# Reordering the ACT and DVE start-up sequences of the MLP up-projection where it overlaps the tail of the output projection

A Trainium2 kernel in raw Bass, reviewed for correctness before it was run.

## The reference

~~~python
import math
import jax, jax.numpy as jnp
from jax import lax
import numpy as np
D_MODEL = 1024
BATCH = 1
SEQ = 1024
DEPTH = 1
DEC_BATCH = 8
DEC_SEQ = 4
PAST_LEN = 4096
PAGE_SIZE = 128
MIX_ATTN = D_MODEL // 2
N_HEADS = 8
HEAD_DIM = MIX_ATTN // N_HEADS
N_KV_HEADS = 2
GROUP = N_HEADS // N_KV_HEADS
CONV_CH = D_MODEL - MIX_ATTN
CONV_W = 31
CMP_BLOCK = 32
CMP_STRIDE = 16
CMP_HID = 2 * HEAD_DIM
SLC_BLOCK = 64
TOP_K = 16
WINDOW = 512
Q_BLOCK = 128
D_FF = 4 * D_MODEL
PLE_DIM = 256
Q_COLS = N_HEADS * HEAD_DIM
KV_COLS = 2 * N_KV_HEADS * HEAD_DIM
GATE_COLS = 3 * N_HEADS
CONV_COLS = 2 * CONV_CH
N_IN = Q_COLS + 3 * KV_COLS + GATE_COLS + CONV_COLS
EPS = 1e-6
NEG = -1e30
FORCE_BONUS = 1e4
kernel_name = "nsa_conformer_parallel_heads_step"
F32 = jnp.float32
def rmsnorm(x, g):
    xf = x.astype(F32)
    y = xf * lax.rsqrt(jnp.mean(xf * xf, -1, keepdims=True) + EPS)
    return (y * g.astype(F32)).astype(x.dtype)
def layernorm(x, g, b):
    xf = x.astype(F32)
    mu = jnp.mean(xf, -1, keepdims=True)
    xc = xf - mu
    y = xc * lax.rsqrt(jnp.mean(xc * xc, -1, keepdims=True) + EPS)
    return (y * g.astype(F32) + b.astype(F32)).astype(x.dtype)
def alibi_slopes():
    s = 2.0 ** (-8.0 * np.arange(1, N_HEADS + 1) / N_HEADS)
    return jnp.asarray(s, F32).reshape(N_KV_HEADS, GROUP)
def masked_softmax(s, mask):
    s = jnp.where(mask, s, NEG)
    e = jnp.where(mask, jnp.exp(s - jnp.max(s, -1, keepdims=True)), 0.0)
    return e / jnp.maximum(jnp.sum(e, -1, keepdims=True), 1e-30)
def compress(kv, w1, w2, pe):
    B, T = kv.shape[:2]
    n_chunk = T // CMP_STRIDE
    c = kv[:, :n_chunk * CMP_STRIDE].reshape(B, n_chunk, CMP_STRIDE, 2, N_KV_HEADS, HEAD_DIM).astype(F32)
    lo = jnp.einsum('bnjchd,cjde->bnche', c, w1[:, :CMP_STRIDE])
    hi = jnp.einsum('bnjchd,cjde->bnche', c, w1[:, CMP_STRIDE:])
    pe_term = jnp.einsum('cjd,cjde->ce', pe, w1)
    pre = lo[:, :-1] + hi[:, 1:] + pe_term[:, None, :]
    return jnp.einsum('bnche,ced->bnchd', jax.nn.gelu(pre), w2).astype(F32)
def nsa_core(q, qpos, gates, cmp_kv, fetch, n_sel, win_kv, win_pos):
    B, Tq = q.shape[:2]
    slopes = alibi_slopes()[:, :, None, None]
    qg = q.reshape(B, Tq, N_KV_HEADS, GROUP, HEAD_DIM).astype(F32) * (HEAD_DIM ** -0.5)
    n_cmp = cmp_kv.shape[1]
    cmp_end = jnp.arange(n_cmp) * CMP_STRIDE + (CMP_BLOCK - 1)
    d_c = qpos[:, None] - cmp_end[None, :]
    s = jnp.einsum('btkgd,bnkd->bkgtn', qg, cmp_kv[:, :, 0]) - slopes * d_c.astype(F32)
    p_cmp = masked_softmax(s, d_c >= 0)
    o_cmp = jnp.einsum('bkgtn,bnkd->btkgd', p_cmp, cmp_kv[:, :, 1])
    ci = jnp.arange(n_cmp)[:, None] * CMP_STRIDE
    sj = jnp.arange(n_sel)[None, :] * SLC_BLOCK
    cover = ((ci + CMP_BLOCK > sj) & (ci < sj + SLC_BLOCK)).astype(F32)
    imp = jnp.einsum('bkgtn,nj->bktj', p_cmp, cover)
    jj = jnp.arange(n_sel)[None, :]
    cur = (qpos // SLC_BLOCK)[:, None]
    forced = (jj == 0) | (jj == cur) | (jj == cur - 1)
    score = jnp.where(jj * SLC_BLOCK <= qpos[:, None], imp, -1.0) + jnp.where(forced, FORCE_BONUS, 0.0)
    _, idx = lax.top_k(score, min(TOP_K, n_sel))
    sel = fetch(idx)
    kpos = idx[..., None] * SLC_BLOCK + jnp.arange(SLC_BLOCK)
    d_s = (qpos[:, None, None] - kpos).reshape(B, N_KV_HEADS, 1, Tq, -1)
    ksel = sel[..., 0, :].reshape(B, N_KV_HEADS, Tq, -1, HEAD_DIM).astype(F32)
    vsel = sel[..., 1, :].reshape(B, N_KV_HEADS, Tq, -1, HEAD_DIM).astype(F32)
    s = jnp.einsum('btkgd,bktmd->bkgtm', qg, ksel) - slopes * d_s.astype(F32)
    p = masked_softmax(s, d_s >= 0)
    o_slc = jnp.einsum('bkgtm,bktmd->btkgd', p, vsel)
    d_w = qpos[:, None] - win_pos[None, :]
    mask_w = (d_w >= 0) & (d_w < WINDOW) & (win_pos[None, :] >= 0)
    s = jnp.einsum('btkgd,bskd->bkgts', qg, win_kv[:, :, 0].astype(F32)) - slopes * d_w.astype(F32)
    p = masked_softmax(s, mask_w)
    o_win = jnp.einsum('bkgts,bskd->btkgd', p, win_kv[:, :, 1].astype(F32))
    g = gates.reshape(B, Tq, 3, N_KV_HEADS, GROUP, 1)
    o = g[:, :, 0] * o_cmp + g[:, :, 1] * o_slc + g[:, :, 2] * o_win
    return o.reshape(B, Tq, MIX_ATTN).astype(q.dtype)
def mixer_inputs(x, g, w_in):
    B, T = x.shape[:2]
    proj = rmsnorm(x, g) @ w_in
    cuts = [int(c) for c in np.cumsum([Q_COLS, KV_COLS, KV_COLS, KV_COLS, GATE_COLS])]
    q, kc, ks, kw, gt, cv = jnp.split(proj, cuts, axis=-1)
    kv = lambda a: a.reshape(B, T, 2, N_KV_HEADS, HEAD_DIM)
    gates = jax.nn.sigmoid(gt.astype(F32)).reshape(B, T, 3, N_HEADS)
    a, b = jnp.split(cv, 2, axis=-1)
    u = a * jax.nn.sigmoid(b)
    return q.reshape(B, T, N_HEADS, HEAD_DIM), kv(kc), kv(ks), kv(kw), gates, u
def conv_tail(hist, conv_w, conv_b, ln_g, ln_b):
    y = lax.conv_general_dilated(hist, conv_w[:, None, :].astype(hist.dtype), (1,), 'VALID',
                                 dimension_numbers=('NWC', 'WIO', 'NWC'),
                                 feature_group_count=CONV_CH) + conv_b
    y = layernorm(y, ln_g, ln_b)
    return y * jax.nn.sigmoid(y)
def layer_tail(x, mix, w_out, g_mlp, w_up, w_down, g_ple, w_ple, w_ple_gate, p):
    x = x + mix @ w_out
    x = x + jnp.square(jax.nn.relu(rmsnorm(x, g_mlp) @ w_up)) @ w_down
    x = x + (p @ w_ple) * jax.nn.sigmoid(rmsnorm(x, g_ple) @ w_ple_gate)
    return x
def nsa_prompt(q, kv_cmp, kv_slc, kv_win, gates, w1, w2, pe):
    B, T = q.shape[:2]
    cmp = compress(kv_cmp, w1, w2, pe)
    n_sel = T // SLC_BLOCK
    blocks = kv_slc.reshape(B, n_sel, SLC_BLOCK, 2, N_KV_HEADS, HEAD_DIM)
    bi = jnp.arange(B)[:, None, None, None]
    hi = jnp.arange(N_KV_HEADS)[None, :, None, None]
    fetch = lambda idx: blocks[bi, idx, :, :, hi, :]
    win_pad = jnp.pad(kv_win, ((0, 0), (WINDOW, 0), (0, 0), (0, 0), (0, 0)))
    def q_block(qs):
        qpos = qs + jnp.arange(Q_BLOCK)
        return nsa_core(lax.dynamic_slice_in_dim(q, qs, Q_BLOCK, 1), qpos,
                        lax.dynamic_slice_in_dim(gates, qs, Q_BLOCK, 1), cmp, fetch, n_sel,
                        lax.dynamic_slice_in_dim(win_pad, qs, WINDOW + Q_BLOCK, 1),
                        qs - WINDOW + jnp.arange(WINDOW + Q_BLOCK))
    out = lax.map(q_block, jnp.arange(T // Q_BLOCK, dtype=jnp.int32) * Q_BLOCK)
    return out.transpose(1, 0, 2, 3).reshape(B, T, MIX_ATTN)
def nsa_sample(q, kv_cmp, kv_slc, kv_win, gates, cache_cmp, cache_slc, cache_win, page_table, w1, w2, pe):
    DB, Tq = q.shape[:2]
    n_pages = page_table.shape[1]
    past_len = n_pages * PAGE_SIZE
    past_cmp = cache_cmp[page_table].reshape(DB, past_len, 2, N_KV_HEADS, HEAD_DIM)
    cmp = compress(jnp.concatenate([past_cmp, kv_cmp.astype(past_cmp.dtype)], 1), w1, w2, pe)
    nb_past = past_len // SLC_BLOCK
    nb_new = -(-Tq // SLC_BLOCK)
    n_sel = nb_past + nb_new
    bpp = PAGE_SIZE // SLC_BLOCK
    pool = cache_slc.reshape(-1, bpp, SLC_BLOCK, 2, N_KV_HEADS, HEAD_DIM)
    new_blocks = jnp.pad(kv_slc, ((0, 0), (0, nb_new * SLC_BLOCK - Tq), (0, 0), (0, 0), (0, 0)))
    new_blocks = new_blocks.reshape(DB, nb_new, SLC_BLOCK, 2, N_KV_HEADS, HEAD_DIM)
    bi = jnp.arange(DB)[:, None, None, None]
    hi = jnp.arange(N_KV_HEADS)[None, :, None, None]
    def fetch(idx):
        pj = jnp.minimum(idx, nb_past - 1)
        page = page_table[bi, pj // bpp]
        past = pool[page, pj % bpp, :, :, hi, :]
        new = new_blocks[bi, jnp.clip(idx - nb_past, 0, nb_new - 1), :, :, hi, :]
        return jnp.where((idx < nb_past)[..., None, None, None], past, new.astype(past.dtype))
    win_buf = cache_win.shape[1]
    win_all = jnp.concatenate([cache_win, kv_win.astype(cache_win.dtype)], 1)
    win_pos = past_len - win_buf + jnp.arange(win_buf + Tq)
    qpos = past_len + jnp.arange(Tq)
    out = nsa_core(q, qpos, gates, cmp, fetch, n_sel, win_all, win_pos)
    return out, win_all[:, -win_buf:]
def setup_inputs(seed: int = 0) -> dict:
    key = jax.random.key(seed)
    ks = jax.random.split(key, 32)
    nrm = lambda k, shape, scale: jax.random.normal(k, shape, F32) * scale
    n_pages = PAST_LEN // PAGE_SIZE
    used = DEC_BATCH * n_pages
    n_pool = used + max(1, used // 4)
    win_buf = min(WINDOW, PAST_LEN)
    page_table = jax.random.permutation(ks[0], n_pool)[:used].reshape(DEC_BATCH, n_pages).astype(jnp.int32)
    return {
        "x_prompt": nrm(ks[1], (BATCH, SEQ, D_MODEL), 1.0),
        "x_sample": nrm(ks[2], (DEC_BATCH, DEC_SEQ, D_MODEL), 1.0),
        "p_prompt": nrm(ks[3], (DEPTH, BATCH, SEQ, PLE_DIM), 1.0),
        "p_sample": nrm(ks[4], (DEPTH, DEC_BATCH, DEC_SEQ, PLE_DIM), 1.0),
        "cache_cmp_kv": nrm(ks[5], (DEPTH, n_pool, PAGE_SIZE, 2, N_KV_HEADS, HEAD_DIM), 1.0),
        "cache_slc_kv": nrm(ks[6], (DEPTH, n_pool, PAGE_SIZE, 2, N_KV_HEADS, HEAD_DIM), 1.0),
        "cache_win_kv": nrm(ks[7], (DEPTH, DEC_BATCH, win_buf, 2, N_KV_HEADS, HEAD_DIM), 1.0),
        "state_conv": nrm(ks[8], (DEPTH, DEC_BATCH, CONV_W - 1, CONV_CH), 0.5),
        "page_table": page_table,
        "g_attn": 1.0 + nrm(ks[9], (DEPTH, D_MODEL), 0.05),
        "w_in": nrm(ks[10], (DEPTH, D_MODEL, N_IN), D_MODEL ** -0.5),
        "w_cmp1": nrm(ks[11], (DEPTH, 2, CMP_BLOCK, HEAD_DIM, CMP_HID), (CMP_BLOCK * HEAD_DIM) ** -0.5),
        "w_cmp2": nrm(ks[12], (DEPTH, 2, CMP_HID, HEAD_DIM), CMP_HID ** -0.5),
        "pe_cmp": nrm(ks[13], (DEPTH, 2, CMP_BLOCK, HEAD_DIM), 0.1),
        "conv_w": nrm(ks[14], (DEPTH, CONV_W, CONV_CH), CONV_W ** -0.5),
        "conv_b": nrm(ks[15], (DEPTH, CONV_CH), 0.01),
        "ln_conv_g": 1.0 + nrm(ks[16], (DEPTH, CONV_CH), 0.05),
        "ln_conv_b": nrm(ks[17], (DEPTH, CONV_CH), 0.01),
        "w_out": nrm(ks[18], (DEPTH, D_MODEL, D_MODEL), D_MODEL ** -0.5),
        "g_mlp": 1.0 + nrm(ks[19], (DEPTH, D_MODEL), 0.05),
        "w_up": nrm(ks[20], (DEPTH, D_MODEL, D_FF), D_MODEL ** -0.5),
        "w_down": nrm(ks[21], (DEPTH, D_FF, D_MODEL), D_FF ** -0.5),
        "g_ple": 1.0 + nrm(ks[22], (DEPTH, D_MODEL), 0.05),
        "w_ple": nrm(ks[23], (DEPTH, PLE_DIM, D_MODEL), PLE_DIM ** -0.5),
        "w_ple_gate": nrm(ks[24], (DEPTH, D_MODEL, D_MODEL), D_MODEL ** -0.5),
        "g_final": 1.0 + nrm(ks[25], (D_MODEL,), 0.05),
    }
def reference(x_prompt, x_sample, p_prompt, p_sample, cache_cmp_kv, cache_slc_kv, cache_win_kv,
              state_conv, page_table, g_attn, w_in, w_cmp1, w_cmp2, pe_cmp, conv_w, conv_b,
              ln_conv_g, ln_conv_b, w_out, g_mlp, w_up, w_down, g_ple, w_ple, w_ple_gate, g_final):
    win_buf = cache_win_kv.shape[2]
    xp, xs = x_prompt, x_sample
    pc, psl, pw, pcv, sc, ssl, sw, scv = [], [], [], [], [], [], [], []
    for i in range(DEPTH):
        q, kc, ksl, kw, gt, u = mixer_inputs(xp, g_attn[i], w_in[i])
        attn = nsa_prompt(q, kc, ksl, kw, gt, w_cmp1[i], w_cmp2[i], pe_cmp[i])
        hist = jnp.pad(u, ((0, 0), (CONV_W - 1, 0), (0, 0)))
        conv = conv_tail(hist, conv_w[i], conv_b[i], ln_conv_g[i], ln_conv_b[i])
        xp = layer_tail(xp, jnp.concatenate([attn, conv], -1), w_out[i], g_mlp[i], w_up[i], w_down[i],
                        g_ple[i], w_ple[i], w_ple_gate[i], p_prompt[i])
        pc.append(kc)
        psl.append(ksl)
        pw.append(jnp.pad(kw, ((0, 0), (win_buf, 0), (0, 0), (0, 0), (0, 0)))[:, -win_buf:])
        pcv.append(hist[:, -(CONV_W - 1):])
        q, kc, ksl, kw, gt, u = mixer_inputs(xs, g_attn[i], w_in[i])
        attn, new_win = nsa_sample(q, kc, ksl, kw, gt, cache_cmp_kv[i], cache_slc_kv[i], cache_win_kv[i],
                                   page_table, w_cmp1[i], w_cmp2[i], pe_cmp[i])
        hist = jnp.concatenate([state_conv[i].astype(u.dtype), u], 1)
        conv = conv_tail(hist, conv_w[i], conv_b[i], ln_conv_g[i], ln_conv_b[i])
        xs = layer_tail(xs, jnp.concatenate([attn, conv], -1), w_out[i], g_mlp[i], w_up[i], w_down[i],
                        g_ple[i], w_ple[i], w_ple_gate[i], p_sample[i])
        sc.append(kc)
        ssl.append(ksl)
        sw.append(new_win)
        scv.append(hist[:, -(CONV_W - 1):])
    y_prompt = rmsnorm(xp, g_final)
    y_sample = rmsnorm(xs, g_final)
    return (y_prompt, y_sample, jnp.stack(pc), jnp.stack(psl), jnp.stack(pw), jnp.stack(pcv),
            jnp.stack(sc), jnp.stack(ssl), jnp.stack(sw), jnp.stack(scv))
_drawn_inputs = setup_inputs
def setup_inputs(seed=0):
    import zlib
    import numpy as np
    out = dict(_drawn_inputs(seed))
    spreads = {}
    factors = {'pe_cmp': 3.042, 'conv_b': 7.129, 'ln_conv_b': 8.0, 'g_ple': 22.639}
    for name, (base, spread) in spreads.items():
        noise = np.random.default_rng([zlib.crc32(name.encode()), seed]).standard_normal(out[name].shape)
        drawn = base * np.exp(spread * noise) if base else spread * noise
        out[name] = __import__('jax').numpy.asarray(drawn.astype(out[name].dtype))
    for name, factor in factors.items():
        out[name] = (out[name] * factor).astype(out[name].dtype)
    return out
~~~

## The kernel before

This version passed the check below.

Parts that the change does not touch are left out, as marked.

~~~python
from contextlib import ExitStack
import concourse.bass as bass
from concourse import mybir
ALU = mybir.AluOpType
ACT = mybir.ActivationFunctionType
AX_X = mybir.AxisListType.X
F32 = mybir.dt.float32
F32R = mybir.dt.float32r
I32 = mybir.dt.int32
ds = bass.ds
P = 128
D = 1024
KT = D // P
T = 1024
QB = T // P
B, NEW = 8, 4
SR = B * NEW
R = T + SR
NCH = 3
CH = R // NCH
PAST, PAGE = 4096, 128
NPG = PAST // PAGE
N_POOL = 320
H, KVH, G, DH = 8, 2, 4, 64
PAIRS = H // KVH
KVC = 2 * KVH * DH
C, CW = 512, 31
CT = C // P
HIST = CW - 1
STRIDE, CBLK = 16, 32
NCS = PAST // STRIDE - 1
NCP = T // STRIDE - 1
SELB = 64
NSEL = PAST // SELB + 1
WIN = 512
FF = 4 * D
PLE = 256
EPS = 1e-6
NEG = -1e30
GRP, ROWS = 4, 32
QSCALE = DH ** -0.5
COL_KV = H * DH
COL_GATE = COL_KV + 3 * KVC
COL_CONV = COL_GATE + 3 * H
# ... lines 45 to 47 left out
class Chip:
# ... lines 49 to 54 left out
    def sem(self, name):
        s = self.nc.alloc_semaphore(name=name)
# ... lines 57 to 66 left out
XT_OFF = 0
RSTD_OFF = 33 * K1
KCS_OFF = RSTD_OFF + 4352
VCS_OFF = KCS_OFF + 8 * K1
SMALL_OFF = VCS_OFF + 8 * K1
AREA = 58 * K1
# ... lines 73 to 162 left out
PROJ_OFF = AREA
U_OFF = PROJ_OFF + 42240
US_OFF = U_OFF + 17376
A_OFF = AREA + 64000
W1_OFF = A_OFF + 2 * 33792
WRAW_OFF = W1_OFF + 16 * K1
REST_OFF = WRAW_OFF + 4096
LATE_OFF = AREA + 149504
VW, VS, VC, KC, KS, KW = range(4, 10)
TILES = [("b", 0), ("a", 0), ("kv", KC), ("b", 1), ("a", 1), ("kv", VC), ("b", 2), ("a", 2), ("kv", VS), ("b", 3), ("a", 3), ("kv", VW),
         ("kv", KS), ("kv", KW), ("q", 0), ("q", 1), ("q", 2), ("q", 3), ("gate", 0)]
KV_COLUMNS = {KC: 0, VC: 1, KS: 2, VS: 3, KW: 4, VW: 5}
NT = len(TILES)
NR = QB + 1
X_BATCHES = ((0, 1, 2), (3, 4, 5), (6, 7, 8))
X_KEPT_ORDER = (0, 6, 7, 8, 2, 3, 4, 5, 1)
AUX = ([f"xn{r}" for r in range(NR)] + [f"xT{r}" for r in X_KEPT_ORDER[1:]] + ["state", "conv"] + [f"rows{r}" for r in range(NR)])
IN_TILE = {1: ("xT6", "xT7"), 2: ("xT8", "xT2"), 3: ("xT3", "xT4"), 4: ("xT5", "xT1"), 6: ("state",), 12: ("conv",),
           14: ("rows0", "rows1", "rows2"), 15: ("rows3", "rows4", "rows5"), 16: ("rows6", "rows7", "rows8")}
CPAIRS = [(None, 0), (None, 1)] + [(b, cc) for b in range(B) for cc in range(2)]
NPAIR = len(CPAIRS)
NST = 4 * NPAIR
HALF_T = STRIDE // 2
PROMPT_W = 68
NST_PROMPT = 8
SP_QUADS = 6
NORM_PAIR = 3
ROOT_PAIR = NORM_PAIR + 2 * NCH
SCALE_PAIR = ROOT_PAIR + 1
SILU_PAIR = SCALE_PAIR + NCH
TABLE_PAIR = NPAIR - 4
# ... lines 194 to 205 left out
def front(c):
# ... lines 207 to 240 left out
    LATE_A = A_OFF + 33792
# ... lines 242 to 246 left out
    NC = 2 * P
    X_OFF = U_OFF + 32 * K1
# ... lines 249 to 275 left out
    W = Weights(c, "win", WRAW_OFF, split_off=KCS_OFF)
    w_in = a["w_in"].rearrange("o (k p) n -> (o p) k n", p=P)
    g_dram = nc.dram_tensor("gates_sampled", [3, 2, P], F32, kind="Internal").ap()
    q_dram = nc.dram_tensor("q_spill", [P, PAIRS * R], F32, kind="Internal").ap()
    pe_dram = nc.dram_tensor("positions_as_chunks", [CBLK, 2, KVH, DH], F32, kind="Internal").ap()
    c.x_spill = nc.dram_tensor("x_spill", [P, KT * R], F32, kind="Internal").ap()
# ... lines 282 to 321 left out
    with (nc.psum_tensor("ps_ab", [P, 2, 512], F32) as ps_ab,
          nc.psum_tensor("ps_p1", [P, NCH, 512], F32) as ps1, nc.psum_tensor("ps_p0", [P, NCH, 512], F32) as ps0, nc.Block() as block):
# ... lines 324 to 828 left out
        def _(pe):
            NG = 3 * KT
# ... lines 831 to 1056 left out
        def _(dve):
            V_ = nc.vector
# ... lines 1059 to 1420 left out
NQ = NPG // 4
NZ = 2 * (NQ + 1)
QK_ = 4 * P
CLAMP = -1e20
MIX_OFF = AREA + 16896
HIY_OFF = AREA + 59136
S_OFF = AREA + 76032
PT_OFF = S_OFF + 38400
RAW_OFF = AREA + 143616
STAT_OFF = RAW_OFF + 8192
ROWS_FREE = B1_OFF + 8192
S_PLACE = {7: 0, 6: 6912, 5: 13312, 4: 0, 3: 5376, 1: 10880, 0: 13312, 2: 14592}
EARLY = [(i, ch) for i in range(2) for ch in range(len(chunks_of(i)))]
EARLY_PIECES = sum(KVH * len(chunks_of(i)[ch]) for i, ch in EARLY)
EARLY_ORDER = [(i, br, e) for i, ch in EARLY for br, _, _ in chunks_of(i)[ch] for e in range(KVH)]
EARLY_EXPS = 12
RAW_PLACE = (AREA + 8192, RAW_OFF, HIY_OFF, HIY_OFF + 8192, AREA)
def attend(c, ps):
    nc, a = c.nc, c.a
    S = c.S + [c.at(f"S{i}", [P, KVH, width_of(i)], F32, S_OFF + 2 * S_PLACE[i]) for i in range(2, QB)]
# ... lines 1441 to 1444 left out
    LOW = 1e20
    raw = [c.at(f"s_raw{s}", [P, 8, 256], F32, RAW_PLACE[s]) for s in range(5)]
    KT_ = [c.at(f"s_KT{s}", [P, QK_], F32, PT_OFF + 8192 + 2048 * s) for s in range(4)]
# ... lines 1448 to 1479 left out
    UNITS = [(g, i) for g in range(G) for i in range(QB)]
    NU = len(UNITS)
    CHUNKS = [chunks_of(i) for g, i in UNITS]
# ... lines 1483 to 1486 left out
    BLOCKS = [blocks_of(i) for g, i in UNITS]
    groups = [(n, k) for n in range(NU) for k in range(0, len(BLOCKS[n]), 2)]
    NG = len(groups)
    first_group = [next(m for m, (u, k) in enumerate(groups) if u == n) for n in range(NU)] + [NG]
    steps = [[m for m in range(a, min(a + 2, first_group[n + 1]))] for n in range(NU) for a in range(first_group[n], first_group[n + 1], 2)]
    NS = len(steps)
# ... lines 1493 to 1498 left out
    FIRST_QUAD, LAST_QUAD = 4, NS - 11
    START = [FIRST_QUAD + (LAST_QUAD - FIRST_QUAD) * z // (NZ - 1) for z in range(NZ)]
    CHOOSE = [0, START[NQ + 1] - 8]
# ... lines 1502 to 1511 left out
    TURNS, SCORES = [], [("p", n, ch) for n in range(2) for ch in range(len(CHUNKS[n]))]
# ... lines 1513 to 1539 left out
    PIECES = []
# ... lines 1541 to 1553 left out
    W = c.W_out
    c.mix_hi, c.mix_lo = c.sem("mix_hi_ready"), c.sem("mix_lo_ready")
    HALF_DMAS = lambda h: 2 if place(h // 2) == 0 else 8
# ... lines 1557 to 1565 left out
    SCALE_ORDER = [(br, e) for br in (1, 2, 0) for e in range(KVH)]
# ... lines 1567 to 1850 left out
    def on_dve(dve):
        V_ = nc.vector
# ... lines 1853 to 2017 left out
HID_OFF = AREA
ACT_OFF = S_OFF
K_ORDER = tuple(range(PAIRS, KT)) + tuple(range(PAIRS))
SPARE = (3, 7, 3)
# ... lines 2022 to 2029 left out
def rest(c):
    nc = c.nc
    before_attention(c)
    with nc.psum_tensor("ps", [P, 8, 512], F32) as ps, nc.Block() as block:
# ... lines 2034 to 2054 left out
HALF = R // 2
HC = HALF // 2
KH = KT // 2
NP = FF // P // 2
A2_OFF = S_OFF + 33792
Z_OFF = AREA + 16896
# ... lines 2061 to 2119 left out
def out_projection(c, ps):
# ... lines 2121 to 2125 left out
    W = c.W_out
    N = HalfOperands(c, 1, W.free, sq)
# ... lines 2128 to 2171 left out
                if t == 0:
                    pe.wait_ge(c.mix_lo, n + 1)
                for m, (w, x) in enumerate(((W.hi, hi), (W.hi, lo), (W.lo, hi))):
                    for j in range(NCH):
                        mm = nc.tensor.matmul(banks[t % 2][:, j, 0:CH], w[t % 2][:, k, :], x(k)[:, CH * j:CH * j + CH],
                                              start=(n == 0 and m == 0), stop=(n == KT - 1 and m == 2))
                if t == KT - 1 and n == CT - 1:
                    mm.then_inc(c.y_used, 1)
            mm.then_inc(W.done, 1)
    def add_rows(dve, t):
        dve.wait_ge(W.done, t + 1)
        nc.vector.tensor_tensor(three(c.xT[:, t, :]), banks[t % 2][:, :, 0:CH], three(c.xT[:, t, :]), ALU.add).then_inc(W.free, 1)
    def on_dve(dve):
        dve.wait_ge(x_back, 32)
        for t in range(KT - 1):
            add_rows(dve, t)
            N.dve(dve, t)
    c.add_out_rows = add_rows
    return on_sp, on_pool, on_act, on_pe, on_dve
FIRST_PRODUCTS = [(0, "p1"), (0, "p7"), (0, "p2"), (0, "p4"), (1, "p1"), (0, "p5"), (0, "p6"), (0, "p3")]
FIRST_BANKS = (0, 1, 2, 3, 0, 1, 2, 0, 1, 3, 2)
KINDS = ("p1", "p2", "p6", "p7", "p4", "p5", "p3")
PRODUCTS = FIRST_PRODUCTS + [(n, kind) for n in range(1, NP) for kind in KINDS if (n, kind) != (1, "p1")]
AT = {p: s for s, p in enumerate(PRODUCTS)}
NS_UP = len(PRODUCTS)
def hidden_up(c, ps):
    nc, a = c.nc, c.a
    N, before = c.N_out, c.W_out
    up = a["w_up"].rearrange("o (k p) n -> p (o k) n", p=P)
    raw = [c.at(f"up_raw{s}", [P, KT, 2 * P], F32, (RAW_OFF, AREA + 50688)[s]) for s in range(2)]
    w_hi = [c.at(f"up_hi{s}", [P, KH, P], F32R, KCS_OFF + 2048 * s) for s in range(4)]
    w_lo = [c.at(f"up_lo{s}", [P, KH, P], F32R, KCS_OFF + 8192 + 2048 * s) for s in range(4)]
    w_sum = [c.at(f"up_sum{s}", [P, KH, P], F32, KCS_OFF + 8192 + 2048 * s) for s in range(4)]
    cs1, cs2 = c.at("cs1", [P, R], F32, Z_OFF), c.at("cs2", [P, R], F32, Z_OFF + 4224)
    t2_neg = c.at("t2_neg", [P, KH, P], F32, Z_OFF + 8448)
    tmp1 = [c.at(f"tmp1_{s}", [P, HALF], F32, (Z_OFF + 10496, c.dead_off)[s]) for s in range(2)]
    tmp2, tmp7 = [c.at(f"tmp{n}", [P, HALF], F32, Z_OFF + 12608 + 2112 * i) for i, n in enumerate((2, 7))]
    warm_root = c.at("warm_root", [P, 1], F32, AREA - 32)
    c.h_dram = nc.dram_tensor("hidden", [FF // P, P, R], F32, kind="Internal").ap()
    raw_loaded = [c.sem(f"up_raw_loaded{s}") for s in range(2)]
    hi_ready, lo_ready, done = c.sem("up_hi_ready"), c.sem("up_lo_ready"), c.sem("up_done")
    t3, t2_part, t2, t4, t1 = c.sem("t3_made"), c.sem("t2_part"), c.sem("t2_made"), c.sem("t4_made"), c.sem("t1_made")
    p1_kept, p7_kept = c.sem("p1_kept"), c.sem("p7_kept")
    u2, u3, u4 = c.sem("u2_made"), c.sem("u3_made"), c.sem("u4_made")
    c11, c21, c12, c22 = c.sem("c11_made"), c.sem("c21_made"), c.sem("c12_made"), c.sem("c22_made")
    r1, r2, h1, h2 = c.sem("r1_made"), c.sem("r2_made"), c.sem("h1_made"), c.sem("h2_made")
    h_stored = [c.sem("h1_stored"), c.sem("h2_stored")]
    summed, rooted, inverse = c.sem("n1_summed"), c.sem("n1_root"), c.sem("n1_inverse")
    consumed = {"p1": p1_kept, "p2": c11, "p6": u2, "p7": p7_kept, "p4": c21, "p5": u4, "p3": c12}
    def block(n, row, col):
        return raw[n % 2][:].rearrange("p (k e) f -> p k e f", e=2)[:, :, row, P * col:P * col + P]
    def bank_of(s):
        return 2 * (FIRST_BANKS[s] if s < len(FIRST_BANKS) else s % 4)
    def product_before(s):
        return next(x for x in range(s - 1, -1, -1) if bank_of(x) == bank_of(s))
    def region(n, kind):
        bank = bank_of(AT[n, kind])
        return ps[:, bank:bank + 2, 0:HC]
    def two(ap):
        return ap.rearrange("p (j n) -> p j n", n=HC)
    def raw_there(eng, n):
        eng.wait_ge(raw_loaded[n % 2], 16 * (n // 2 + 1))
    def on_sp(sp):
        def pair(n):
            if n == 0:
                sp.wait_ge(before.lo_ready, KT)
            elif n == 1:
                sp.wait_ge(before.done, KT)
            else:
                sp.wait_ge(lo_ready, AT[n - 2, "p3"] + 1)
            sp.dma_start(raw[n % 2][:], up[:, :, 2 * P * n:2 * P * n + 2 * P]).then_inc(raw_loaded[n % 2], 16)
        def store(n, half):
            if n == 0:
                sp.wait_ge((r1, r2)[half], 1)
            else:
                sp.wait_ge((h1, h2)[half], n)
            sp.dma_start(c.h_dram[2 * n + half], (cs1, cs2)[half][:]).then_inc(h_stored[half], 16)
        pair(0)
        pair(1)
        for b in range(B):
            c.store(sp, a["sample_win"][0, b, 0:WIN - NEW], a["cache_win_kv"][0, b, NEW:WIN])
        c.store(sp, a["sample_conv"][0, :, 0:HIST - NEW, :], a["state_conv"][0, :, NEW:HIST, :])
        for n in range(NP - 2):
            pair(n + 2)
            store(n, 0)
            store(n, 1)
        c.store_hidden = store
    def on_pool(pool):
        def low(s):
            n, kind = PRODUCTS[s]
            src = {"p1": lambda: block(n, 0, 0), "p2": lambda: block(n, 1, 0), "p3": lambda: block(n, 1, 1),
                   "p6": lambda: t2_neg[:]}.get(kind, lambda: w_sum[s % 4][:])()
            pool.wait_ge(hi_ready, s + 1)
            nc.gpsimd.tensor_tensor(w_lo[s % 4][:], src, w_hi[s % 4][:].bitcast(F32), ALU.subtract).then_inc(lo_ready, 1)
        def third(n):
            pool.wait_ge(p7_kept, n + 1)
            pool.wait_ge(u2, n + 1)
            after(pool, h_stored[0], 16 * n)
            nc.gpsimd.tensor_tensor(cs1[:, HALF:R], tmp2[:], tmp7[:], ALU.add).then_inc(u3, 1)
        def lower_right(n):
            pool.wait_ge(c12, n + 1)
            nc.gpsimd.tensor_tensor(cs2[:, HALF:R], cs2[:, HALF:R], tmp7[:], ALU.add).then_inc(c22, 1)
        for s in range(3):
            low(s)
        N.pool(pool, KT - 1)
        low(3)
        for s in range(4, NS_UP):
            n, kind = PRODUCTS[s - 4]
            if s == AT[0, "p6"] + 3:
                third(0)
            elif kind == "p7" and n:
                third(n)
            low(s)
            if kind == "p3":
                lower_right(n)
        third(NP - 1)
        c.lower_right = lower_right
    def on_act(act):
        def high(s):
            n, kind = PRODUCTS[s]
            if s >= 4:
                act.wait_ge(done, s - 3)
            elif s < 2:
                act.wait_ge(before.done, KT - 1)
            else:
                act.wait_ge(before.done, KT)
            if kind in ("p1", "p2", "p3"):
                raw_there(act, n)
                src = block(n, int(kind != "p1"), int(kind == "p3"))
            elif kind == "p6":
                act.wait_ge(t2, n + 1)
                src = t2_neg[:]
            else:
                act.wait_ge({"p7": t3, "p4": t4, "p5": t1}[kind], n + 1)
                src = w_sum[s % 4][:]
            nc.scalar.activation(w_hi[s % 4][:], src, ACT.Copy).then_inc(hi_ready, 1)
        def keep_p1(n):
            act.wait_ge(done, AT[n, "p1"] + 1)
            after(act, u2, n - 1)
            after(act, c11, n - 1)
            nc.scalar.activation(two(tmp1[n % 2][:]), region(n, "p1"), ACT.Copy).then_inc(p1_kept, 1)
        def keep_p7(n):
            act.wait_ge(done, AT[n, "p7"] + 1)
            after(act, c22, n)
            nc.scalar.activation(two(tmp7[:]), region(n, "p7"), ACT.Copy).then_inc(p7_kept, 1)
        def square(n, half):
            act.wait_ge((r1, r2)[half], n + 1)
            x = (cs1, cs2)[half]
            nc.scalar.activation(x[:], x[:], ACT.Square).then_inc((h1, h2)[half], 1)
        def s1_part(m):
            nc.scalar.activation(N.s1[2][:, m, :], N.x(2 * m, 1), ACT.Copy, scale=N.g(2 * m)).then_inc(N.s1_part, 1)
        def operand_high(ops, made, ready, m):
            act.wait_ge(made, m + 1)
            nc.scalar.activation(ops[0][:, m, :], ops[2][:, m, :], ACT.Copy).then_inc(ready, 1)
        s1_high = lambda m: operand_high(N.s1, N.s1_sum, N.s1_hi, m)
        s2_high = lambda m: operand_high(N.s2, N.s2_sum, N.s2_hi, m)
        s4_high = lambda m: operand_high(N.s4, N.s4_sum, N.s4_hi, m)
        nc.scalar.activation(warm_root[:], c.eps[:], ACT.Sqrt)
        high(0)
        high(1)
        act.wait_ge(c.y_used, 1)
        for m in range(3):
            s1_part(m)
        for m in range(3):
            s1_high(m)
        for m in range(3):
            s2_high(m)
        high(2)
        N.act(act, KT - 1)
        s1_part(3)
        high(3)
        keep_p1(0)
        s1_high(3)
        s2_high(3)
        keep_p7(0)
        high(4)
        high(5)
        high(6)
        act.wait_ge(N.added, KT)
        s4_high(0)
        act.wait_ge(summed, 1)
        act.wait_ge(c.zeroed, 2)
        nc.scalar.activation(three(c.rstd[:]), ps[:, 2:2 + NCH, 0:CH], ACT.Sqrt, bias=c.eps_col[:, 0:1], scale=1.0 / D).then_inc(rooted, 1)
        for m in range(1, KH):
            s4_high(m)
        high(7)
        keep_p1(1)
        high(8)
        high(9)
        high(10)
        for s in range(11, NS_UP):
            n, kind = PRODUCTS[s - 4]
            if kind == "p1":
                keep_p1(n)
            elif kind == "p7":
                keep_p7(n)
            high(s)
            if kind == "p5" and n:
                square(n, 0)
            elif kind == "p2" and n >= 2:
                square(n - 1, 1)
        c.keep_p7, c.square_hidden = keep_p7, square
    def on_pe(pe):
        def product(s, first=None):
            n, kind = PRODUCTS[s]
            bank = bank_of(s)
            ops, c0 = {"p1": (N.a11, 0), "p2": (N.a2, 0), "p4": (N.a2, HALF), "p7": (N.s3, 0), "p5": (N.s1, 0), "p6": (N.s2, 0), "p3": (N.s4, 0)}[kind]
            pe.wait_ge(hi_ready, s + 1)
            for k in range(KH):
                if first is not None:
                    first(k)
                for m in range(2):
                    for j in range(2):
                        nc.tensor.matmul(ps[:, bank + j, 0:HC], w_hi[s % 4][:, k, :], ops[m][:, k, c0 + HC * j:c0 + HC * j + HC],
                                         start=(k == 0 and m == 0), stop=False)
            pe.wait_ge(lo_ready, s + 1)
            for k in range(KH):
                for j in range(2):
                    mm = nc.tensor.matmul(ps[:, bank + j, 0:HC], w_lo[s % 4][:, k, :], ops[0][:, k, c0 + HC * j:c0 + HC * j + HC],
                                          start=False, stop=(k == KH - 1))
            mm.then_inc(done, 1)
        def mean_squares():
            pe.wait_ge(N.added, KT)
            pe.wait_ge(p7_kept, 1)
            pe.wait_ge(c11, 1)
            for j in range(NCH):
                mm = nc.tensor.matmul(ps[:, 2 + j, 0:CH], c.ones[:], c.rstd[:, CH * j:CH * j + CH], start=True, stop=True)
            mm.then_inc(summed, 1)
        pe.wait_ge(before.free, KT - 1)
        pe.wait_ge(N.lo, KT - 1)
        product(0)
        pe.wait_ge(N.s3_lo, KH)
        product(1)
        pe.wait_ge(before.free, KT)
        product(2, lambda k: pe.wait_ge(N.lo, 2 * k + 2))
        pe.wait_ge(c.o_kept, c.n_units)
        product(3)
        mean_squares()
        for s in range(4, NS_UP):
            n, kind = PRODUCTS[product_before(s)]
            if s == 5:
                pe.wait_ge(rooted, 1)
            pe.wait_ge(consumed[kind], n + 1)
            made = {(0, "p5"): N.s1_lo, (0, "p6"): N.s2_lo, (0, "p3"): N.s4_lo}.get(PRODUCTS[s])
            product(s, made and (lambda k: pe.wait_ge(made, k + 1)))
    def on_dve(dve):
        V_ = nc.vector
        def slot(n, kind):
            s = AT[n, kind]
            if s >= 4:
                dve.wait_ge(done, s - 3)
            elif s < 2:
                dve.wait_ge(before.done, KT - 1)
            else:
                dve.wait_ge(before.done, KT)
            return w_sum[s % 4][:]
        def make_t3(n):
            raw_there(dve, n)
            V_.tensor_tensor(slot(n, "p7"), block(n, 1, 1), block(n, 0, 1), ALU.subtract).then_inc(t3, 1)
        def make_t2(n):
            raw_there(dve, n)
            if n:
                dve.wait_ge(lo_ready, AT[n - 1, "p6"] + 1)
            V_.tensor_tensor(t2_neg[:], block(n, 0, 1), block(n, 1, 1), ALU.subtract).then_inc(t2_part, 1)
            dve.wait_ge(t2_part, n + 1)
            V_.tensor_tensor(t2_neg[:], t2_neg[:], block(n, 0, 0), ALU.subtract).then_inc(t2, 1)
        def make_t4(n):
            dve.wait_ge(t2, n + 1)
            V_.tensor_tensor(slot(n, "p4"), block(n, 1, 0), t2_neg[:], ALU.add).then_inc(t4, 1)
        def make_t1(n):
            V_.tensor_tensor(slot(n, "p5"), block(n, 0, 1), block(n, 0, 0), ALU.subtract).then_inc(t1, 1)
        def upper_left(n):
            dve.wait_ge(done, AT[n, "p2"] + 1)
            dve.wait_ge(p1_kept, n + 1)
            after(dve, h_stored[0], 16 * n)
            V_.tensor_tensor(two(cs1[:, 0:HALF]), region(n, "p2"), two(tmp1[n % 2][:]), ALU.add).then_inc(c11, 1)
        def second(n):
            dve.wait_ge(done, AT[n, "p6"] + 1)
            dve.wait_ge(p1_kept, n + 1)
            after(dve, u3, n)
            V_.tensor_tensor(two(tmp2[:]), region(n, "p6"), two(tmp1[n % 2][:]), ALU.add).then_inc(u2, 1)
        def fourth(n):
            dve.wait_ge(done, AT[n, "p5"] + 1)
            dve.wait_ge(u2, n + 1)
            after(dve, h_stored[1], 16 * n)
            V_.tensor_tensor(two(cs2[:, HALF:R]), region(n, "p5"), two(tmp2[:]), ALU.add).then_inc(u4, 1)
        def lower_left(n):
            dve.wait_ge(done, AT[n, "p4"] + 1)
            dve.wait_ge(u3, n + 1)
            V_.tensor_tensor(two(cs1[:, HALF:R]), region(n, "p4"), two(cs1[:, HALF:R]), ALU.add).then_inc(c21, 1)
        def upper_right(n):
            dve.wait_ge(done, AT[n, "p3"] + 1)
            dve.wait_ge(u4, n + 1)
            V_.tensor_tensor(two(cs2[:, 0:HALF]), region(n, "p3"), two(cs2[:, HALF:R]), ALU.add).then_inc(c12, 1)
        def rectify(n, half):
            if half == 0:
                dve.wait_ge(c11, n + 1)
                dve.wait_ge(c21, n + 1)
            else:
                dve.wait_ge(c12, n + 1)
                dve.wait_ge(c22, n + 1)
            x = (cs1, cs2)[half][:]
            V_.scalar_tensor_tensor(out=x, in0=x, scalar=0.0, in1=c.rstd[:] if n else x, op0=ALU.max, op1=ALU.mult).then_inc((r1, r2)[half], 1)
        def s1_sum(m):
            dve.wait_ge(N.s1_part, m + 1)
            x = N.s1[2][:, m, :]
            V_.scalar_tensor_tensor(out=x, in0=N.x(2 * m + 1, 1), scalar=N.g(2 * m + 1), in1=x, op0=ALU.mult, op1=ALU.add).then_inc(N.s1_sum, 1)
        def s2_sum(m):
            dve.wait_ge(N.s1_sum, m + 1)
            V_.scalar_tensor_tensor(out=N.s2[2][:, m, :], in0=N.x(2 * m, 0), scalar=N.g(2 * m), in1=N.s1[2][:, m, :],
                                    op0=ALU.mult, op1=ALU.subtract).then_inc(N.s2_sum, 1)
        def s4_sum(m):
            dve.wait_ge(N.s2_sum, m + 1)
            V_.scalar_tensor_tensor(out=N.s4[2][:, m, :], in0=N.x(2 * m + 1, 0), scalar=N.g(2 * m + 1), in1=N.s2[2][:, m, :],
                                    op0=ALU.mult, op1=ALU.add).then_inc(N.s4_sum, 1)
        def operand_low(ops, high, ready, m):
            dve.wait_ge(high, m + 1)
            V_.tensor_tensor(ops[1][:, m, :], ops[2][:, m, :], ops[0][:, m, :].bitcast(F32), ALU.subtract).then_inc(ready, 1)
        def invert(j):
            dve.wait_ge(rooted, 1)
            x = c.rstd[:, CH * j:CH * j + CH]
            V_.reciprocal(x, x).then_inc(inverse, 1)
        make_t3(0)
        for m in range(3):
            s1_sum(m)
        for m in range(3):
            s2_sum(m)
        for m in range(3):
            operand_low(N.s1, N.s1_hi, N.s1_lo, m)
        c.add_out_rows(dve, KT - 1)
        make_t2(0)
        N.dve(dve, KT - 1)
        make_t4(0)
        s1_sum(3)
        s2_sum(3)
        operand_low(N.s1, N.s1_hi, N.s1_lo, 3)
        upper_left(0)
        make_t1(0)
        for m in range(KH):
            s4_sum(m)
        for m in range(KH):
            operand_low(N.s2, N.s2_hi, N.s2_lo, m)
        for m in range(KH):
            operand_low(N.s4, N.s4_hi, N.s4_lo, m)
        make_t2(1)
        second(0)
        fourth(0)
        lower_left(0)
        rectify(0, 0)
        make_t3(1)
        make_t4(1)
        upper_right(0)
        make_t1(1)
        invert(0)
        second(1)
        upper_left(1)
        invert(1)
        rectify(0, 1)
        invert(2)
        lower_left(1)
        make_t2(2)
        fourth(1)
        dve.wait_ge(inverse, NCH)
        rectify(1, 0)
        for n in range(2, NP):
            upper_right(n - 1)
            make_t3(n)
            make_t4(n)
            upper_left(n)
            make_t1(n)
            rectify(n - 1, 1)
            second(n)
            if n + 1 < NP:
                lower_left(n)
                rectify(n, 0)
                make_t2(n + 1)
                fourth(n)
        c.last_pair = lower_left, rectify, fourth, upper_right
    c.up_done, c.up_lo, c.h_stored, c.consumed = done, lo_ready, h_stored, consumed
    return on_sp, on_pool, on_act, on_pe, on_dve
BLOCK_KINDS = ("p1", "p2", "p7", "p6", "p4", "p3", "p5")
BLOCK_GROUPS = 3
F_BLOCKS = 2
NSTEP = len(BLOCK_KINDS) * BLOCK_GROUPS
NM = KT // 2
T_KINDS = ("p7", "p6", "p4", "p5")
SUM_KINDS = ("p7", "p6", "p3", "p5")
TWO_LOADS = ("p7", "p5")
STEP_KIND = [BLOCK_KINDS[st % 7] for st in range(NSTEP)]
def down_blocks(c, ps):
    nc, a = c.nc, c.a
    down = a["w_down"].rearrange("o (k p) n -> p (o k) n", p=P)
    slots = [S_OFF + 16896 * n for n in range(3)]
    op_hi = [c.at(f"dn_op_hi{n}", [P, KH, HALF], F32R, slots[n]) for n in range(3)]
    op_lo = [c.at(f"dn_op_lo{n}", [P, KH, HALF], F32R, slots[n] + 8448) for n in range(3)]
    op_first = [c.at(f"dn_op_first{n}", [P, KH, HALF], F32, slots[n]) for n in range(3)]
    op_raw = [c.at(f"dn_op_raw{n}", [P, KH, HALF], F32, slots[n] + 8448) for n in range(3)]
    t_sum = c.at("dn_t_sum", [P, KH, NM * P], F32, S_OFF + 50688)
    u = c.at("dn_u", [P, NM, HALF], F32, AREA + 33792)
    run = c.at("dn_run", [P, KH, HALF], F32, AREA + 42240)
    BLOCK_OFF = ({(0, 0): RAW_OFF, (1, 0): AREA + 59136, (0, 1): AREA + 67328, (1, 1): AREA + 50688},
                 {(0, 0): AREA, (1, 1): AREA + 8192, (0, 1): AREA + 16384, (1, 0): AREA + 24576})
    blocks = [{jk: c.at(f"dn_w{n}_{jk[0]}{jk[1]}", [P, KH, NM * P], F32, off) for jk, off in BLOCK_OFF[n].items()} for n in range(2)]
    w_hi = [c.at(f"dn_hi{n}", [P, KH, P], F32R, KCS_OFF + 2048 * n) for n in range(4)]
    w_lo = [c.at(f"dn_lo{n}", [P, KH, P], F32R, KCS_OFF + 8192 + 2048 * n) for n in range(4)]
    block_loaded = [{jk: c.sem(f"dn_w{n}_{jk[0]}{jk[1]}_loaded") for jk in BLOCK_OFF[n]} for n in range(2)]
    op_loaded = [c.sem(f"dn_op_loaded{n}") for n in range(3)]
    t_made, op_sum, op_high_ready, op_low_ready = c.sem("dn_t_made"), c.sem("dn_op_sum"), c.sem("dn_op_hi"), c.sem("dn_op_lo")
    hi_ready, lo_ready, done, kept, joined = c.sem("dn_hi"), c.sem("dn_lo"), c.sem("dn_done"), c.sem("dn_kept"), c.sem("dn_joined")
    def n_kept(st, mp):
        if st < 0:
            return 0
        per = [2 if k in ("p1", "p7", "p5") else 1 for k in STEP_KIND]
        return 2 * sum(per[:st]) + per[st] * (mp + 1)
    def n_sums(st, h):
        return 2 * sum(k in SUM_KINDS for k in STEP_KIND[:st]) + h + 1
    def n_turns(st, mp):
        return 2 * sum(k in T_KINDS for k in STEP_KIND[:st]) + mp + 1
    def t_user_before(st):
        return next((x for x in range(st - 1, -1, -1) if STEP_KIND[x] in T_KINDS), None)
    def operand_there(eng, st):
        eng.wait_ge(op_loaded[st % 3], 16 * sum(2 if STEP_KIND[x] in TWO_LOADS else 1 for x in range(st % 3, st + 1, 3)))
    def block_there(eng, st, jk):
        g = st // 7
        eng.wait_ge(block_loaded[g % 2][jk], 16 * KH * (g // 2 + 1))
        return blocks[g % 2][jk]
    def on_sp(sp):
        def block(g, j, e):
            f0 = F_BLOCKS + 8 * g
            src = down[:, f0:f0 + 8, :].rearrange("p (q j) (m e c) -> p j e q m c", j=2, e=2, c=P)[:, j, e]
            dst = blocks[g % 2][j, e][:].rearrange("p q (m c) -> p q m c", c=P)
            for q in range(KH):
                sp.dma_start(dst[:, q], src[:, q]).then_inc(block_loaded[g % 2][j, e], 16)
        def operand(st):
            f0, n, kind = F_BLOCKS + 8 * (st // 7), st % 3, STEP_KIND[st]
            if st >= 3:
                sp.wait_ge(done, 4 * (st - 2))
            else:
                sp.wait_ge(c.up_done, AT[NP - 1, ("p1", "p7", "p4")[st]] + 1)
            for half in range(2):
                sp.wait_ge(c.h_stored[half], 16 * (f0 // 2 + 4))
            def load(dst, i, j):
                src = c.h_dram[f0:f0 + 8].rearrange("(q j) p r -> j p q r", j=2)[j]
                sp.dma_start(dst[n][:], src[:, :, HALF * i:HALF * i + HALF]).then_inc(op_loaded[n], 16)
            if kind == "p7":
                load(op_first, 0, 0)
                load(op_raw, 1, 0)
            elif kind == "p5":
                load(op_first, 1, 0)
                load(op_raw, 1, 1)
            else:
                load(op_raw, *{"p1": (0, 0), "p2": (0, 1), "p3": (0, 1), "p4": (1, 1), "p6": (1, 1)}[kind])
        sp.wait_ge(c.up_lo, AT[NP - 2, "p3"] + 1)
        block(0, 0, 0)
        c.store_hidden(NP - 2, 0)
        operand(0)
        c.store_hidden(NP - 2, 1)
        sp.wait_ge(c.up_done, AT[NP - 1, "p6"] + 1)
        block(0, 1, 0)
        operand(1)
        c.store_hidden(NP - 1, 0)
        operand(2)
        block(0, 0, 1)
        sp.wait_ge(c.up_lo, NS_UP)
        block(0, 1, 1)
        c.store_hidden(NP - 1, 1)
        operand(3)
        sp.wait_ge(c.up_done, NS_UP)
        for half in range(2):
            sp.wait_ge(c.h_stored[half], 16 * NP)
        for j, e in ((0, 0), (1, 1), (0, 1), (1, 0)):
            block(1, j, e)
        for st in range(4, NSTEP):
            operand(st)
            if st == 9:
                sp.wait_ge(lo_ready, 28)
                for j, e in ((0, 0), (1, 1), (0, 1), (1, 0)):
                    block(2, j, e)
    def on_pool(pool):
        def low(q):
            st, m = divmod(q, NM)
            src = {"p1": (0, 0), "p2": (1, 0), "p3": (1, 1)}.get(STEP_KIND[st])
            src = blocks[st // 7 % 2][src] if src else t_sum
            pool.wait_ge(hi_ready, q + 1)
            nc.gpsimd.tensor_tensor(w_lo[q % 4][:], src[:, :, P * m:P * m + P], w_hi[q % 4][:].bitcast(F32), ALU.subtract).then_inc(lo_ready, 1)
        low(0)
        low(1)
        low(2)
        c.lower_right(NP - 1)
        for q in range(3, NM * NSTEP):
            low(q)
    def on_act(act):
        def weights_high(q):
            st, m = divmod(q, NM)
            kind = STEP_KIND[st]
            if q < 4:
                act.wait_ge(c.up_done, NS_UP - 3 + q)
            else:
                act.wait_ge(done, q - 3)
            if kind in T_KINDS:
                act.wait_ge(t_made, n_turns(st, m // 2))
                src = t_sum
            else:
                src = block_there(act, st, {"p1": (0, 0), "p2": (1, 0), "p3": (1, 1)}[kind])
            nc.scalar.activation(w_hi[q % 4][:], src[:, :, P * m:P * m + P], ACT.Copy).then_inc(hi_ready, 1)
        def operand_high(st, h):
            n, kind, x = st % 3, STEP_KIND[st], slice(2 * h, 2 * h + 2)
            if kind in SUM_KINDS:
                act.wait_ge(op_sum, n_sums(st, h))
            else:
                operand_there(act, st)
            src = run if kind in ("p7", "p6", "p3") else op_raw[n]
            nc.scalar.activation(op_hi[n][:, x, :], src[:, x, :], ACT.Copy).then_inc(op_high_ready, 1)
# ... lines 2685 to 2727 left out
    def on_dve(dve):
        V_ = nc.vector
# ... lines 2730 to 2827 left out
GROUPS = (4, 4)
F_FIRST = (0, 4)
F_ORDER = tuple(range(F_BLOCKS + 8 * BLOCK_GROUPS, FF // P)) + (0, 1)
F_PLACE = [AREA + 8448 * i for i in (0, 1, 5, 6, 2, 3, 4, 7)]
UNSCALED = (F_ORDER.index(0), F_ORDER.index(1))
N_DOWN = len(GROUPS) * KT
def hidden_down(c, ps):
    nc, a = c.nc, c.a
    NF = len(F_ORDER)
# ... lines 2837 to 2841 left out
    W = Weights(c, "wd", RAW_OFF, 2, KT, KCS_OFF)
    N = NextNorm(c, "m", 2, W.free, sq, N_DOWN - KT)
    c.W_mlp, c.N_mlp, c.sq = W, N, sq
    PK = PLE // P
# ... lines 2846 to 2968 left out
    def on_dve(dve):
        V_ = nc.vector
# ... lines 2971 to 3016 left out
PARTS = ((0, 768, ((0, 384), (384, 768))), (768, R, ((768, R),)))
USES = [(0, r, r) for r in range(KT)] + [(1, r, 6 + n) for n, r in enumerate((6, 7, 5, 4, 3, 2, 1, 0))]
NUSE = len(USES)
def embedding(c, ps):
    nc, a = c.nc, c.a
    PK = PLE // P
# ... lines 3023 to 3038 left out
    FIRST_ROW = KT + 2
    LAST_USES = (KT - 1, NUSE - 1)
# ... lines 3041 to 3043 left out
    TURN_BANKS, SUM_BANK = (1, 5, 3), 2
    LATE_BANKS = {6: 0, 7: 4, 8: 6}
# ... lines 3046 to 3247 left out
    def on_dve(dve):
        V_ = nc.vector
# ... lines 3250 to 3297 left out
INPUTS = ("x_prompt", "x_sample", "p_prompt", "p_sample", "cache_cmp_kv", "cache_slc_kv", "cache_win_kv", "state_conv",
          "page_table", "g_attn", "w_in", "w_cmp1", "w_cmp2", "pe_cmp", "conv_w", "conv_b", "ln_conv_g", "ln_conv_b",
          "w_out", "g_mlp", "w_up", "w_down", "g_ple", "w_ple", "w_ple_gate", "g_final")
OUTPUTS = (("y_prompt", (1, T, D)), ("y_sample", (B, NEW, D)),
# ... lines 3302 to 3305 left out
def kernel(**inputs):
# ... lines 3307 to 3312 left out
    for name in INPUTS:
        x = _np.ascontiguousarray(inputs[name])
        arrays[f"in_{name}_dram"] = x
        tensors[name] = nc.dram_tensor(f"in_{name}_dram", x.shape, _mybir.dt.from_np(x.dtype), kind="ExternalInput").ap()
    for name, shape in OUTPUTS:
        tensors[name] = nc.dram_tensor(f"out_{name}_dram", shape, _mybir.dt.float32, kind="ExternalOutput").ap()
# ... lines 3319 to 3322 left out
~~~

## The change

The up-projection `hidden_up` runs Winograd-style half-block products, and its first operands and weight sums are made while the output projection finishes its last tile. The change puts the weight sums `t2` and `t4`, the last residual add and the last norm step earlier on DVE. The `s2` operand sums and their high parts move behind them on DVE and ACT. It also moves `make_t2(1)` behind `second(0)` and `fourth(0)`, so that PSUM banks are released sooner and the early products wait less.

~~~diff
--- before.py
+++ after.py
@@ -2333,14 +2333,14 @@
         for m in range(3):
             s1_part(m)
         for m in range(3):
             s1_high(m)
-        for m in range(3):
-            s2_high(m)
         high(2)
         N.act(act, KT - 1)
         s1_part(3)
         high(3)
+        for m in range(3):
+            s2_high(m)
         keep_p1(0)
         s1_high(3)
         s2_high(3)
         keep_p7(0)
@@ -2491,18 +2491,18 @@
             dve.wait_ge(rooted, 1)
             x = c.rstd[:, CH * j:CH * j + CH]
             V_.reciprocal(x, x).then_inc(inverse, 1)
         make_t3(0)
+        make_t2(0)
         for m in range(3):
             s1_sum(m)
+        c.add_out_rows(dve, KT - 1)
+        make_t4(0)
+        N.dve(dve, KT - 1)
         for m in range(3):
             s2_sum(m)
         for m in range(3):
             operand_low(N.s1, N.s1_hi, N.s1_lo, m)
-        c.add_out_rows(dve, KT - 1)
-        make_t2(0)
-        N.dve(dve, KT - 1)
-        make_t4(0)
         s1_sum(3)
         s2_sum(3)
         operand_low(N.s1, N.s1_hi, N.s1_lo, 3)
         upper_left(0)
@@ -2512,11 +2512,11 @@
         for m in range(KH):
             operand_low(N.s2, N.s2_hi, N.s2_lo, m)
         for m in range(KH):
             operand_low(N.s4, N.s4_hi, N.s4_lo, m)
-        make_t2(1)
         second(0)
         fourth(0)
+        make_t2(1)
         lower_left(0)
         rectify(0, 0)
         make_t3(1)
         make_t4(1)
~~~

## The check

The check is the build for the chip, then a run in the instruction-level simulator with its race detector on. The run must end, and the outputs must be finite and agree with the reference within bounds. The ways it can end:

A. it passes
B. a data race: two accesses to the same memory (SBUF, PSUM or DRAM) that nothing orders, a PSUM bank conflict among them
C. a semaphore race: a wait that different increments can meet, or an increment or clear that is not ordered with a wait and can change what the wait sees
D. deadlock or hang: instructions wait on each other for ever, whether the build finds the cycle, the simulator stops, or the run times out
E. NaN or inf turns up in an output or on the way
F. wrong values: finite, but they differ from the reference by more than the check allows
G. a read of memory that was never written or still holds another tile's data, or an access out of bounds
H. the build refuses the kernel: no space, an operand or instruction that the hardware rules do not allow, or a check of the builder such as low-precision accumulation
I. the chip stops the program with an error

## The review, before the run

The change only reorders code. Semaphores, buffers and arithmetic are unchanged, so the risks are a cycle between engines and a buffer touched before its old owner has finished.

**Cycles at the start.**
- New DVE order: `make_t3(0)`, `make_t2(0)`, `s1_sum` 0..2, `add_out_rows(7)`, `make_t4(0)`, `N.dve(7)`, `s2_sum` 0..2, s1 lows, `s1_sum(3)`.
- New ACT order: `high(0)`, `high(1)`, the `y_used` wait, `s1_part` and `s1_high` 0..2, `high(2)`, `N.act(7)`, `s1_part(3)`, `high(3)`, `s2_high` 0..2, `keep_p1(0)`.
- `high(3)` needs t4 = 1, which DVE now makes before `N.dve(7)`.
- `s2_high` needs `s2_sum`, which follows `N.dve(7)`. ACT has already issued `N.act(7)` by then.
- `upper_left(0)` needs `p1_kept`, which follows `s2_high` 0..2, and their sums come earlier on DVE. No cycle is visible.

**Cycle around `make_t2(1)`.**
- `second(0)` needs done = 7, that is products 0 to 6.
- `high(6)` and `low(6)` need only t2 = 1, and the s2 lows are issued before `second(0)`.
- `high(9)` needs t2 = 2, but nothing up to product 6 waits for `high(9)`. Safe.

**Semaphore counts.** Each of `s1_part`, `s1_sum`, `s2_sum`, `s1_hi`, `s2_hi`, `hi_ready`, t2 and t4 keeps one incrementing engine and the same internal order. Every m + 1 or n + 1 target still names the same event.

**Operand sums.** `s2_sum(m)` still precedes `operand_low(N.s1, …, m)`, and `s4_sum` still precedes the s2 lows. Lows written over the sums would remain in the same order as before.

**Weight slots.**
- `make_t4(0)` uses slot 3, and `slot` waits for `before.done` = KT. Safe.
- `make_t2(1)` still waits for `lo_ready` = AT[0,"p6"] + 1 = 7 before it overwrites `t2_neg`. Safe.

**First write of `t2_neg`.** This place deserves the least trust.
- `make_t2(0)` has no slot wait. For n = 0 the only explicit wait in front of its first write is `raw_there(dve, 0)`.
- That load is issued after `before.lo_ready` = KT. This proves that the last weight tile is split, not that its matmuls have run.
- In the old order `make_t2(0)` followed `c.add_out_rows(dve, KT - 1)`, which waits for `W.done` = 8, so all out-projection matmuls were complete.
- In the new order the strongest preceding fact comes from `make_t3(0)`, whose slot 1 waits for `before.done` = KT - 1 = 7. PE may still be in tile t = 7.

What lies at that address:
- `t2_neg` is at `Z_OFF + 8448` with `Z_OFF = AREA + 16896`, so it covers AREA+25344 to AREA+27392.
- `MIX_OFF` is also `AREA + 16896`. A row tile is R·4 = 4224 bytes, so `t2_neg` starts exactly at tile 2 of the mix region.
- The out-projection needs hi and lo for 8 tiles, 16 tiles in all. AREA up to `S_OFF` holds 18, and `HIY_OFF` evidently holds the four y-hi tiles.
- `K_ORDER` is 4..7 then 0..3. `y_used` fires at t = 7, n = CT - 1 and releases only the convolution half, which s1 and s2 then reuse.
- The Z region cannot be that released half: `cs1`, `cs2`, `t2_neg` and the temporaries live there together with s1 and s2. It most likely holds attention operands, read at t = 7, n = 4..7.
- If so, PE reads `x(k)` for k = 2 at n = 6 with nothing ordering it against the DVE write of `t2_neg`. Even a `y_used` wait would not cover it.

Other Z users shown (`keep_p1(0)`, `upper_left(0)` and `second(0)` among them) come after `W.done` = 8, which fits this reading. The exact mix allocation is not in the excerpt, so a gap at tile 6 cannot be excluded, though only two spare tiles exist.

Shapes, dtypes, PSUM regions and numerics are unchanged. A race detector should report the unordered write and read before any comparison of values.

Chances: A 20%, B 71%, C 2%, D 3%, E 0.5%, F 2%, G 1%, H 0.3%, I 0.2%.

Forecast: B.

## The result

The version failed with a data race.

~~~text
RaceCondition: Single-core race (core 0)
READ(mix_lo_9994) without proper synchronization with prior op WRITE(t2_neg_10085) which is DVE instruction #1320, but this READ is only synchronized with DVE instructions through #1312.
Prior Instruction I-28848 : DVE TensorTensor wait:S[t2_part]>=1 out=[dt.float32@t2_neg_10085_set:[[512, 128], [1, 512]]] in=[dt.float32@t2_neg_10085_set:[[512, 128], [1, 512]], dt.float32@up_raw0_10069_set:[[2048, 128], [512, 4], [1, 128]]] op=AluOpType.subtract  update:S[t2_made]++1
Current Instruction I-20863 :  PE Matmult out=[dt.float32@ps_set+2048:[[4096, 128], [1, 352]]] in=[dt.float32r@mix_lo_9994_set+2112:[[4224, 128], [1, 352]], dt.float32r@wo_hi1_10000_set+256:[[1024, 128], [1, 128]]] start_tensor_calc=False stop_tensor_calc=False tile_size=(128, 128) tile_position=(0, 0) 
~~~

## The repair

A later version passed the same check. Against the failing version:

~~~diff
--- before.py
+++ after.py
@@ -2486,24 +2486,24 @@
                                     op0=ALU.mult, op1=ALU.add).then_inc(N.s4_sum, 1)
         def operand_low(ops, high, ready, m):
             dve.wait_ge(high, m + 1)
             V_.tensor_tensor(ops[1][:, m, :], ops[2][:, m, :], ops[0][:, m, :].bitcast(F32), ALU.subtract).then_inc(ready, 1)
         def invert(j):
             dve.wait_ge(rooted, 1)
             x = c.rstd[:, CH * j:CH * j + CH]
             V_.reciprocal(x, x).then_inc(inverse, 1)
         make_t3(0)
-        make_t2(0)
         for m in range(3):
             s1_sum(m)
         c.add_out_rows(dve, KT - 1)
+        make_t2(0)
+        N.dve(dve, KT - 1)
         make_t4(0)
-        N.dve(dve, KT - 1)
         for m in range(3):
             s2_sum(m)
         for m in range(3):
             operand_low(N.s1, N.s1_hi, N.s1_lo, m)
         s1_sum(3)
         s2_sum(3)
         operand_low(N.s1, N.s1_hi, N.s1_lo, 3)
         upper_left(0)
         make_t1(0)
~~~

## Which parts matter

Each of these was run through the same check:

- only the part of the repair at lines 2495 to 2495 (from `make_t2(0)`) of the failing version: deadlocked ("DeadlockException: Deadlock detected! / simulate(): machine quiescent with 43 timeline(s) still parked — deadlock: /   core 0 I-13915: parked on SemWait { wait: SyncWait { sync_type: semaphore, id: 159, ant_name: Some("up_lo_ready"), wait_mode: sem_ge_imm, wait_value: Some(8), wait_reg: None }, receive_overhead_ns: 0 }")
- only the part of the repair at lines 2499 to 2500 (from `make_t4(0)`) of the failing version: failed with a data race, as before

## Why

**The fault.** The change put `make_t2(0)` directly behind `make_t3(0)` on DVE, ahead of `c.add_out_rows(dve, KT - 1)`. For n = 0 the first write of `t2_neg` waits only for `raw_there(dve, n)`, because the `lo_ready` wait stands under `if n:`. The second write adds only a wait on `t2_part`, which DVE itself raises.

The strongest fact in front of it about the output projection comes from `make_t3(0)`. There `slot(0, "p7")` has AT = 1, so it waits for `before.done` at KT - 1 = 7. `mm.then_inc(W.done, 1)` fires once per output tile, so 7 means that tiles t = 0..6 are finished. Tile t = 7 may still be running.

**The message in numbers.**
- The prior instruction waits for `t2_part` >= 1 and reads `up_raw0` from offset 0. That is the second subtract of `make_t2(0)`.
- `mix_lo` has 4224 elements per partition, which is four tiles of R = 1056. Offset 2112 = 2 · 1056 is tile 2, first third (j = 0).
- `wo_hi1` at offset 256 = 2 · 128 is also k = 2, in the slot used when t is odd.
- The operands are `W.hi` and `lo`, so m = 1.
- All tiles up to t = 6 are ordered before the write by the wait for 7, so the matmul belongs to t = 7. `K_ORDER` is 4..7 then 0..3, so k = 2 stands at n = 6.
- `t2_neg` starts at `Z_OFF + 8448`, and `Z_OFF` equals `MIX_OFF`. 8448 bytes is 2112 floats, so a `mix_lo` placed at `MIX_OFF` would have its tile 2 start exactly there. The line that places it is left out, but the report confirms the overlap.

PE had synchronised with DVE only through instruction #1312, and the write is #1320. The order that is needed runs the other way: DVE must wait for the PE reads. In the version before, `add_out_rows` supplied it, because `add_rows` waits for `W.done` at t + 1 = 8.

**The repair.** It deletes the early `make_t2(0)` and places it behind `c.add_out_rows(dve, KT - 1)`. `W.done` = 8 is raised by the last matmul of the last tile, so every read of `mix_lo` by the output projection is then over. This cures the fault, since a real completion wait now stands in front of the write.

The two separate runs show that deletion and insertion are one move.

- **Deletion alone** leaves no `make_t2(0)` at all. On DVE, `make_t4(0)` then waits for t2 >= 1. Only `make_t2` raises t2, and the next one, `make_t2(1)`, stands later in the same DVE stream. So DVE parks for ever. ACT cannot pass `high(3)`, which waits for t4. `hi_ready` therefore never exceeds 3, Pool cannot pass `low(3)`, and `lo_ready` cannot exceed 3. The quoted wait for `up_lo_ready` >= 8 fits SP's `pair(2)`, which asks for AT[0, "p3"] + 1 = 8; PE's `product(7)` asks for the same value but cannot have been reached.
- **Insertion alone** (this part also holds the `N.dve` swap named below) emits `make_t2(0)` twice, and the early one still races.

**What has nothing to do with it.** The ACT reorder, the later `s2_sum` calls, the earlier `add_out_rows` and the later `make_t2(1)` all remain in the version that passed.

**What is not settled.** The repair also puts `N.dve(dve, KT - 1)` back in front of `make_t4(0)`. No run isolates that swap. The waits shown for `make_t4(0)` (t2 and `before.done` = KT) hold in either order, so moving only `make_t2(0)` may be enough (not run, and the body of `N.dve` is left out).

## On a chip

It could do harm: if the DVE write lands before PE has read tile 2 of `mix_lo`, the last output tile is summed with weight differences in place of some low parts, and the residual is silently wrong. This rests on the code and on the Trainium skill's "Trainium Architecture — The Big Picture", which says that the engines run in parallel and that unsynchronised access to the same memory is a real hazard. Whether the write wins on silicon depends on timing that no run shows.

## The review in hindsight

The forecast was right, in both letter and place. The deciding step was to ask what still stood in front of the moved call: "In the new order the strongest preceding fact comes from `make_t3(0)`, whose slot 1 waits for `before.done` = KT - 1 = 7." Comparing that with the old predecessor's wait for `W.done` = 8 exposed the gap of exactly one output tile.

The second useful step was address arithmetic. It turned `Z_OFF + 8448` into tile 2 of the region at `MIX_OFF`, and so named the read "for k = 2 at n = 6"; the report's offsets confirm k = 2, which `K_ORDER` puts at n = 6.

The review could not tell which operand lay there, because the allocation is left out. It said so and kept 20% for a pass. The operand turned out to be `mix_lo`. The places it closed also held: the version that passed keeps the ACT reorder and the later `make_t2(1)`. No real flaw is visible.

## What to carry to other kernels

When a call is moved up within one engine's stream, list the waits it inherited from the calls it used to follow; its own body may hold none that guards its output on the first trip. Then compare the counts: here 7 of 8 tiles finished was not enough, and the missing one was the reader. Work out which earlier tensor lies at the address of its output, because an aliased buffer may be protected only by an unrelated call's wait. When a call is moved, check that it is neither lost nor emitted twice: the run without it deadlocked and the run with both copies still raced.
